# A change to a kernel

A Trainium2 kernel in Tile. Each change is traced through the code before it is run; then its result is given, and at the end why.

## The inputs

From the reference program:

~~~python
D_MODEL = 2048
BATCH = 1
SEQ = 256
DEPTH = 1
ATTN_WIDTH = D_MODEL // 2
CONV_WIDTH = D_MODEL - ATTN_WIDTH
HEAD_DIM = 128
N_HEADS = ATTN_WIDTH // HEAD_DIM
IN_COLS = 3 * ATTN_WIDTH + 2 * CONV_WIDTH
BLOCK = 256
TOP_BLOCKS = 3
Q_CHUNK = 16
CONV_K = 31
N_BUCKETS = 32
MAX_DISTANCE = 128
N_GROUPS = 4
EXPERTS_PER_GROUP = 8
N_EXPERTS = N_GROUPS * EXPERTS_PER_GROUP
EXPERT_TOP_K = 2
D_EXPERT = 256
PLE_DIM = 256
ALPHA = (2 * DEPTH) ** 0.25
BETA = (8 * DEPTH) ** -0.25
LN_EPS = 1e-5
kernel_name = "hymba_moba_conformer_hmoe_deepnorm"
_drawn_inputs = setup_inputs
def setup_inputs(seed: int = 0) -> dict:
    key = jax.random.key(seed)
    ks = jax.random.split(key, 24)
    f32 = jnp.float32
    nrm = lambda k, shape, s: jax.random.normal(k, shape, f32) * s
    return {
        "x": nrm(ks[0], (BATCH, SEQ, D_MODEL), 1.0),
        "p": nrm(ks[1], (DEPTH, BATCH, SEQ, PLE_DIM), 1.0),
        "w_in": nrm(ks[2], (DEPTH, D_MODEL, IN_COLS), D_MODEL ** -0.5),
        "conv_w": nrm(ks[3], (DEPTH, CONV_K, CONV_WIDTH), CONV_K ** -0.5),
        "conv_b": nrm(ks[4], (DEPTH, CONV_WIDTH), 0.02),
        "conv_ln_g": 1.0 + nrm(ks[5], (DEPTH, CONV_WIDTH), 0.02),
        "conv_ln_b": nrm(ks[6], (DEPTH, CONV_WIDTH), 0.02),
        "w_out": nrm(ks[7], (DEPTH, ATTN_WIDTH + CONV_WIDTH, D_MODEL), BETA * D_MODEL ** -0.5),
        "rel_bias": nrm(ks[8], (N_BUCKETS, N_HEADS), 0.5),
        "ln1_g": 1.0 + nrm(ks[9], (DEPTH, D_MODEL), 0.02),
        "ln1_b": nrm(ks[10], (DEPTH, D_MODEL), 0.02),
        "router_g_w": nrm(ks[11], (DEPTH, D_MODEL, N_GROUPS), D_MODEL ** -0.5),
        "router_g_b": nrm(ks[12], (DEPTH, N_GROUPS), 0.01),
        "router_e_w": nrm(ks[13], (DEPTH, D_MODEL, N_EXPERTS), D_MODEL ** -0.5),
        "router_e_b": nrm(ks[14], (DEPTH, N_EXPERTS), 0.01),
        "expert_w_gu": nrm(ks[15], (DEPTH, N_EXPERTS, D_MODEL, 2 * D_EXPERT), D_MODEL ** -0.5),
        "expert_w_down": nrm(ks[16], (DEPTH, N_EXPERTS, D_EXPERT, D_MODEL), BETA * D_EXPERT ** -0.5),
        "ln2_g": 1.0 + nrm(ks[17], (DEPTH, D_MODEL), 0.02),
        "ln2_b": nrm(ks[18], (DEPTH, D_MODEL), 0.02),
        "ple_w": nrm(ks[19], (DEPTH, PLE_DIM, D_MODEL), 0.5 * PLE_DIM ** -0.5),
        "ple_gate_w": nrm(ks[20], (DEPTH, D_MODEL, D_MODEL), D_MODEL ** -0.5),
    }
def setup_inputs(seed=0):
    import zlib
    import numpy as np
    out = dict(_drawn_inputs(seed))
    spreads = {}
    factors = {'conv_b': 3.532,
     'conv_ln_g': 6.003,
     'conv_ln_b': 5.896,
     'router_g_b': 6.491,
     'router_e_b': 5.383,
     'ln2_g': 2.909,
     'ln2_b': 2.928}
    for name, (base, spread) in spreads.items():
        noise = np.random.default_rng([zlib.crc32(name.encode()), seed]).standard_normal(out[name].shape)
        drawn = base * np.exp(spread * noise) if base else spread * noise
        out[name] = __import__('jax').numpy.asarray(drawn.astype(out[name].dtype))
    for name, factor in factors.items():
        out[name] = (out[name] * factor).astype(out[name].dtype)
    return out
~~~

## The kernel

This version passes the check below. Parts that the changes do not touch are left out, as marked.

~~~python
from contextlib import ExitStack, contextmanager
from itertools import product
import numpy as np
import concourse.bass as bass
import concourse.tile as tile
from concourse import mybir
from concourse._compat import with_exitstack
F32 = mybir.dt.float32
F32R = mybir.dt.float32r
I32 = mybir.dt.int32
AF = mybir.ActivationFunctionType
ALU = mybir.AluOpType
AX = mybir.AxisListType
SP = mybir.EngineType.SP
P = 128
T = 256
NT = 2
D = 2048
KT = D // P
# ... lines 20 to 22 left out
NE = 32
EPG = 8
NG = 4
CH = 512
NCH = D // CH
NB = 32
EPS = 1e-5
ALPHA = 2.0 ** 0.25
# ... lines 31 to 37 stand in the diff
AFF_LATE = 300
WOUT = ((0, (0, 1)), (1, (0, 1)), (2, (0, 1)), (0, (2, 3)), (1, (2, 3)), (2, (2, 3)), (3, (0, 1, 2, 3)))
TAPS = 1.6
# ... lines 41 to 46 stand in the diff
OSB = 4
WARM = (0, 20)
SCB = 3
UB = 6
PTB = 1
WSB = 3
def _t5_bucket(n):
    n = np.maximum(n, 0)
# ... lines 55 to 59 left out
def _constants():
    cols, where = [], {}
    def put(name, a):
# ... lines 63 to 65 left out
        cols.append(full)
# ... lines 67 to 93 left out
_SMALLS = (("convw", CT * CONV_K), ("convb", CT), ("clng", CT), ("clnb", CT), ("relb", NH),
           ("rw", KT * 36), ("rb", 36), ("g1c", KT), ("b1c", KT), ("g2c", KT), ("b2c", KT), ("pT", 2 * T))
# ... lines 96 to 103 left out
def tile_trunk(ctx, tc, xT, x, smalls, consts, win_m, win_v, wout, lnrows,
               gu, dn, plew, wgate, out):
    nc = tc.nc
    PE, ACT, DVE, POOL = nc.tensor, nc.scalar, nc.vector, nc.gpsimd
    @contextmanager
    def later(off):
        p = tc.cur_priority
        tc.cur_priority = p + off
        yield
        tc.cur_priority = p
    base = ctx.enter_context(tc.tile_pool(name="base", bufs=1))
    ringp = ctx.enter_context(tc.tile_pool(name="ring", bufs=RING))
    ps = ctx.enter_context(tc.tile_pool(name="ps", bufs=1, space=bass.MemoryType.PSUM))
    dram = ctx.enter_context(tc.tile_pool(name="dram", bufs=1, space=bass.MemoryType.DRAM))
    wsp = ctx.enter_context(tc.tile_pool(name="ws", bufs=WSB))
    rp = ctx.enter_context(tc.tile_pool(name="rp", bufs=1, side="right"))
    NC1 = _CE
    cst = base.tile([P, NC1], F32, name="cst")
# ... lines 122 to 129 stand in the diff
    def C(name):
        o, n = _CW[name]
        return cst[:, o:o + n] if o < NC1 else cst2[:, o - NC1:o - NC1 + n]
    def S_(name):
        o, n = _SW[name]
# ... lines 135 to 142 stand in the diff
        ACT.copy(h, src)
        return DVE.tensor_tensor(l, src, h.bitcast(F32), op=ALU.subtract)
    taps = []
    due, turn = [0.0], [0]
    rate = [TAPS]
    def step():
        turn[0] = 1 - turn[0]
        i = turn[0] if len(taps) > 1 else 0
        if next(taps[i], taps) is taps:
            taps.pop(i)
    def fill(ins):
        due[0] = min(due[0] + rate[0], 4 * rate[0]) if taps else 0.0
        with tc.issue_after(ins.ins):
# ... lines 156 to 158 left out
    def wsplit(src, name):
        h = wsp.tile([P, CH], F32R, tag="wh", name=f"{name}h")
        l = wsp.tile([P, CH], F32R, tag="wl", name=f"{name}l")
        fill(split(src, h, l))
        return h, l
    @contextmanager
    def in_order():
        traced = nc.cur_bb.bb.instructions
        mark = traced[-1]
        yield
# ... lines 169 to 178 left out
    def tok(t):
        return slice(t * P, (t + 1) * P)
    def mm_tok(outs, xh_, xl_, wh, wl, first, last):
        for t, o in enumerate(outs):
            PE.matmul(o, xh_(t), wh, start=first, stop=False)
            PE.matmul(o, xl_(t), wh, start=False, stop=False)
        for t, o in enumerate(outs):
            PE.matmul(o, xh_(t), wl, start=False, stop=last)
    def mm_last(outs, xh_, xl_, items):
        for t, o in enumerate(outs):
            for i, (kt, wh, wl) in enumerate(items):
                PE.matmul(o, xh_(kt, t), wh, start=False, stop=False)
                PE.matmul(o, xl_(kt, t), wh, start=False, stop=False)
                PE.matmul(o, xh_(kt, t), wl, start=False, stop=i == len(items) - 1)
    def warm(n, name):
        if n:
            o = pst([P, CH], f"warm{name}", "x")
            for _ in range(n):
                PE.matmul(o[:, :P], C("ident"), C("ident"), start=True, stop=True)
    def rstd_of(var, r, tmp, n):
        ACT.activation(r, var, AF.Sqrt, bias=epsc, scale=1.0)
        DVE.tensor_scalar(tmp, var, EPS, None, op0=ALU.add)
        DVE.reciprocal(r, r)
        if n is None:
            DVE.tensor_tensor(tmp, tmp, r, op=ALU.mult)
            DVE.tensor_tensor(tmp, tmp, r, op=ALU.mult)
        else:
            for t in range(n):
                c = slice(t, t + 1)
                DVE.scalar_tensor_tensor(tmp[:, c], r[:, c], r[:, c], tmp[:, c], op0=ALU.mult, op1=ALU.mult)
        DVE.tensor_scalar(tmp, tmp, -0.5, 1.5, op0=ALU.mult, op1=ALU.add)
        DVE.tensor_tensor(r, r, tmp, op=ALU.mult)
    wa0 = ringp.tile([P, D], F32, tag="ring", name="wa0")
    wg0 = ringp.tile([P, D], F32, tag="ring", name="wg0")
    xstage = [ringp.tile([P, D], F32, tag="ring", name=f"xT{i}") for i in range(2)]
    for q in range(4):
        qs, hs = slice(q * CH, (q + 1) * CH), slice(q % 2 * 1024, (q % 2 + 1) * 1024)
        nc.sync.dma_start(wa0[:, qs], win_m[24, :, qs])
        nc.sync.dma_start(xstage[q // 2][:, hs], xT[q // 2, :, hs])
        nc.sync.dma_start(wg0[:, qs], win_m[32, :, qs])
    xh = [ap.tile([P, 8, T], F32R, name=f"xh{i}") for i in range(2)]
    xl = [ap.tile([P, 8, T], F32R, name=f"xl{i}") for i in range(2)]
    def x_split(q):
        i = q // 2
        for k in range(q % 2 * 4, q % 2 * 4 + 4, XS):
            ks = slice(k, k + XS)
# ... lines 225 to 232 stand in the diff
            before(hf)
        for k in range(4):
            kt = hf * 4 + k
            a, b = X(kt)
            PE.matmul(o, wh[:, k * P:(k + 1) * P], a, start=kt == 0, stop=False)
            PE.matmul(o, wh[:, k * P:(k + 1) * P], b, start=False, stop=False)
        for k in range(4):
            kt = hf * 4 + k
            PE.matmul(o, wl[:, k * P:(k + 1) * P], X(kt)[0], start=False, stop=kt == KT - 1)
    def projT(m, name, between=(), w=None):
        w = w or load(win_m[m], f"w{name}")
# ... lines 244 to 267 left out
    def running(total, each, c):
        if c == 1:
            yield DVE.tensor_tensor(total, each[0], each[1], op=ALU.add)
        elif c > 1:
            yield DVE.tensor_tensor(total, total, each[c], op=ALU.add)
    for c in range(CT):
# ... lines 274 to 276 left out
        else:
# ... lines 278 to 281 left out
            wa1 = load(win_m[25], "wa1")
# ... lines 283 to 290 left out
        def convolve(c, u, y):
            for k in range(1, CONV_K):
                yield DVE.scalar_tensor_tensor(y, u[:, k:k + T], cw[:, c, k:k + 1], y, op0=ALU.mult, op1=ALU.add)
            yield from running(ysum, [yall[:, i] for i in range(CT)], c)
        taps.append(convolve(c, u, y))
# ... lines 296 to 301 left out
    for c in range(2):
        o = [pst([P, CH], f"pv{c}{t}", "g") for t in range(NT)]
        for g in range(4):
            w = load(win_v[c, g], f"wv{c}{g}")
            for k in range(4):
                kt = g * 4 + k
                wh, wl = wsplit(w[:, k * CH:(k + 1) * CH], f"wsv{c}{kt}")
                a, b = X(kt)
                mm_tok(o, lambda t: a[:, tok(t)], lambda t: b[:, tok(t)], wh, wl, kt == 0, kt == KT - 1)
        for t in range(NT):
            ACT.copy(v[t][:, c * CH:(c + 1) * CH], o[t])
    def conv_norm():
# ... lines 314 to 316 left out
        for c in range(CT):
            yield DVE.tensor_tensor(yall[:, c], yall[:, c], mean, op=ALU.subtract)
            ACT.activation(sq[c], yall[:, c], AF.Square)
            yield from running(ysum, sq, c)
# ... lines 321 to 324 left out
        with tc.issue_after(last_exp[0].ins):
            rstd_of(cvar, crs, ctmp, None)
        yield
        for c in range(CT):
            yield DVE.tensor_tensor(yall[:, c], yall[:, c], crs, op=ALU.mult)
            cs = ap.tile([P, T], F32, tag="sg", bufs=2, name=f"cs{c}")
            with tc.issue_after(last_exp[0].ins):
                last_swish[:] = [
                    ACT.activation(cs, yall[:, c], AF.Silu, bias=S_("clnb")[:, c:c + 1], scale=S_("clng")[:, c:c + 1])]
            yield split(cs, mixh[NH + c], mixl[NH + c])
    last_exp = []
    class Head:
# ... lines 337 to 363 left out
        def values(self):
            h = self.h
            av = pst([P, CH], f"av{h}", "d")[:, :T]
            hs = slice(h * P, (h + 1) * P)
            PE.matmul(av, v[0][:, hs], self.pt[:, 0:T], start=True, stop=False)
            PE.matmul(av[:, P:], v[1][:, hs], self.pt[:, T:], start=False, stop=True)
            split(av, mixh[h], mixl[h])
# ... lines 371 to 388 left out
    def after(first, then):
        for g in first:
            yield from g
        yield from then
# ... lines 393 to 403 left out
    def router_setup():
        nc.sync.dma_start(rw, smalls[:, _SE:_SE + _RN])
        for i, rows in enumerate((lng, lnb)):
            for c in range(NCH):
                nc.sync.dma_start(rows[c], lnrows[i:i + 1, c * CH:(c + 1) * CH].to_broadcast([P, CH]))
                scaled = ACT.mul(rows[c], rows[c], ALPHA)
        with tc.issue_after(scaled.ins):
            ACT.activation(dum, epsc, AF.Sqrt)
        rw3 = R_("rw").rearrange("p (k n) -> p k n", k=KT)
        gW = rw3
        bW = bp.tile([P, KT, 36], F32, name="bW")
        DVE.tensor_tensor(bW, rw3, R_("b1c").unsqueeze(2).to_broadcast([P, KT, 36]), op=ALU.mult)
        DVE.tensor_tensor(gW, rw3, R_("g1c").unsqueeze(2).to_broadcast([P, KT, 36]), op=ALU.mult)
# ... lines 417 to 426 left out
    outs, kept, held = {}, [], []
    for c, gs in WOUT:
        if c not in outs:
            outs[c] = [pst([P, CH], f"po{c}{t}", "d" if c == 2 else "g") for t in range(NT)]
        for g in gs:
            if g == 2:
                drain()
            w = load(wout[c, g], f"wo{c}{g}")
            for k in range(4):
                kt = g * 4 + k
                wh, wl = wsplit(w[:, k * CH:(k + 1) * CH], f"wso{c}{kt}")
                if c == 3 and kt >= KT - WSB:
                    held.append((kt, wh, wl))
                else:
                    mm_tok(outs[c], lambda t: mixh[kt][:, tok(t)], lambda t: mixl[kt][:, tok(t)], wh, wl,
                           kt == 0, kt == KT - 1)
        if held:
            mm_last(outs[c], lambda kt, t: mixh[kt][:, tok(t)], lambda kt, t: mixl[kt][:, tok(t)], held)
        if gs[-1] < 3:
            continue
        if c == 0:
            stA.close()
            sp = stS.enter_context(tc.tile_pool(name="sp", bufs=1))
            bp = stB.enter_context(tc.tile_pool(name="bp", bufs=1))
            rw = bp.tile([P, _RN], F32, name="rw")
            lng = [sp.tile([P, CH], F32, tag="Yh", bufs=4, name=f"lng{c}") for c in range(NCH)]
# ... lines 453 to 458 stand in the diff
            stats(z[t], st1[t], c)
        zT = [sp.tile([P, 2, T], F32, tag="XT", bufs=XTB, name=f"zT{c}{j}") for j in range(2)]
        for j in range(2):
            tp = pst([P, 2, T], f"zp{c}{j}", "x")
            for k, t in product(range(2), range(NT)):
                kt = c * 4 + 2 * j + k
                PE.transpose(tp[:, k, tok(t)], z[t][:, kt * P:(kt + 1) * P], C("ident"))
            (DVE.tensor_copy if c == 3 and j == 1 else ACT.copy)(zT[j], tp)
        kept.append((c, zT))
        if c < 2:
            continue
        if c == 2:
            lgp = [pst([P, CH], f"lgp{t}", "d")[:, :36] for t in range(NT)]
        for t, (c, zT), k in product(range(NT), kept, range(4)):
# ... lines 473 to 480 stand in the diff
            DVE.bn_aggr(mv[:, t], sts[t])
        r = pool.tile([P, NT], F32, name=f"r{name}")
        tmp = pool.tile([P, NT], F32, name=f"rt{name}")
        rstd_of(mv[:, :, 1], r, tmp, NT)
# ... lines 485 to 499 stand in the diff
            ACT.activation(z[t][:, cs], z[t][:, cs], AF.Identity, bias=mvr[t][2], scale=mvr[t][1])
    def turned(c, norm):
        tps_ = []
        for j in range(2):
            tp = pst([P, 2, T], f"tr{norm}{c}{j}", "x")
            for k in range(2):
                kt = c * 4 + j * 2 + k
                for t in range(NT):
                    PE.transpose(tp[:, k, t * P:(t + 1) * P], z[t][:, kt * P:(kt + 1) * P], C("ident"))
            tps_.append(tp)
        return tps_
    def hidden(c, tps_, pool, tag, bufs, norm):
        tmps = []
        for j, tp in enumerate(tps_):
            tmp = pool.tile([P, 2, T], F32, tag=tag, bufs=bufs, name=f"tm{norm}{c}{j}")
            for k in range(2):
                kt = c * 4 + j * 2 + k
                g_, b_ = (gbc[:, 2 * norm + i, kt:kt + 1] for i in range(2))
                if j:
                    DVE.tensor_scalar(tmp[:, k], tp[:, k], g_, b_, op0=ALU.mult, op1=ALU.add)
                else:
                    ACT.activation(tmp[:, k], tp[:, k], AF.Identity, bias=b_, scale=g_)
# ... lines 522 to 532 stand in the diff
            DVE.tensor_tensor(z[t][:, cs], z[t][:, cs], lng[c], op=ALU.mult)
            DVE.tensor_tensor(z[t][:, cs], z[t][:, cs], lnb[c], op=ALU.add)
    order = rp.tile([1, NE], I32, name="order")
    comb = rp.tile([P, NT, NE], F32, name="comb")
    def sources(src):
        kind, i = src
        if kind == "static":
            gs = [gu[i, g] for g in range(4)]
            ds_ = [dn[i, k] for k in range(2)]
        else:
            e = nc.values_load(order[0:1, i:i + 1], engines=[SP], min_val=0, max_val=NE - 1,
                               skip_runtime_bounds_check_because="an expert's index from a permutation")
            gs = [gu[bass.ds(e, 1), g].rearrange("o p f -> (o p) f") for g in range(4)]
            ds_ = [dn[bass.ds(e, 1), k].rearrange("o p f -> (o p) f") for k in range(2)]
        return f"{kind[0]}{i}", gs, ds_
    def down_at(k, n):
        o = k * 1024 + n % 2 * CH
        return slice(o, o + CH)
    last_silu = []
    def activate(nat, w, name):
        at = rp.tile([P, T], F32, tag="at", bufs=2, name=f"at{name}")
        last_silu[:] = [ACT.activation(at, nat[:, :T], AF.Silu)]
        DVE.scalar_tensor_tensor(at, at, w, nat[:, T:], op0=ALU.mult, op1=ALU.mult)
        return at
    class Dense:
        def __init__(self, src, cw_):
            self.cw_ = cw_
# ... lines 560 to 567 stand in the diff
            if kt // 4 not in self.gp:
                self.fetch(kt // 4)
            k = kt % 4
            self.ws[kt] = wsplit(self.gp[kt // 4][:, k * CH:(k + 1) * CH], f"wsg{self.name}{kt}")
        def mm(self, kt):
# ... lines 573 to 582 stand in the diff
                    self.prep(kt)
# ... lines 584 to 589 stand in the diff
            ah = rp.tile([P, 2, T], F32R, tag="dah", name=f"dah{name}")
            al = rp.tile([P, 2, T], F32R, tag="dal", name=f"dal{name}")
            for t in range(NT):
                at = activate(self.F[t], self.cw_(t), f"{name}{t}")
                tp = pst([P, 2, P], f"dtp{name}{t}", "x")
                for k in range(2):
                    PE.transpose(tp[:, k], at[:, k * P:(k + 1) * P], C("ident"))
                split(tp, ah[:, :, t * P:(t + 1) * P], al[:, :, t * P:(t + 1) * P])
            if not hasattr(self, "dp"):
                self.fetch_down()
            dp = self.dp
            for n in range(NCH):
                cs = slice(n * CH, (n + 1) * CH)
                o = [pst([P, CH], f"do{name}{n}{t}", "g") for t in range(NT)]
                for k in range(2):
                    wh, wl = wsplit(dp[n // 2][:, down_at(k, n)], f"wsd{name}{n}{k}")
                    mm_tok(o, lambda t: ah[:, k, tok(t)], lambda t: al[:, k, tok(t)], wh, wl, k == 0, k == 1)
                for t in range(NT):
                    DVE.tensor_tensor(z[t][:, cs], z[t][:, cs], o[t], op=ALU.add)
                if n == 1:
# ... lines 610 to 617 stand in the diff
    perm = bp.tile([NE, NE], F32, name="perm")
    sc = rp.tile([P, 2, NT, NE], F32, name="sc")
    poss = sc[:, 0]
    combs = sc[:, 1]
    def selection():
        G_ = lg[:, :, 0:NG]
        E_ = lg[:, :, NG:]
        off = rt("off", 36)
# ... lines 626 to 673 left out
    def places(pg_, rr, ka, kx, Aas):
# ... lines 675 to 687 left out
        last = DVE.tensor_tensor(comb, comb, cmb2, op=ALU.add)
        tps = pst([P, CH], "tps", "d")
        for t in range(NT):
            PE.transpose(tps[:NE, t * P:(t + 1) * P], pm[:, t], C("ident"))
            PE.transpose(tps[:NE, T + t * P:T + (t + 1) * P], comb[:, t], C("ident"))
        tsb = bp.tile([NE, 2 * T], F32, name="tsb")
        ACT.copy(tsb, tps[:NE])
        srt = pst([P, 2, NT, NE], "srt", "d")
        for i in range(2):
            for t in range(NT):
# ... lines 698 to 704 stand in the diff
            W = P + 64 if G == 4 else P
            io = C("iota1")[:, :M].unsqueeze(1).to_broadcast([P, G, M])
            Sw = sp.tile([P, NT, P], F32, tag="Sw", name=f"Sw{name}{b}")
            for t in range(NT):
                DVE.tensor_tensor(
                    S[:, t, b, :P].rearrange("p (g m) -> p g m", g=G), io,
                    poss[:, t, r0:r0 + G].unsqueeze(2).to_broadcast([P, G, M]), op=ALU.is_equal)
                if G == 4:
                    DVE.tensor_copy(S[:, t, b, P:W], S[:, t, b, :W - P].bitcast(F32))
                DVE.tensor_tensor(
                    Sw[:, t].rearrange("p (g m) -> p g m", g=G),
                    S[:, t, b, :P].bitcast(F32).rearrange("p (g m) -> p g m", g=G),
                    combs[:, t, r0:r0 + G].unsqueeze(2).to_broadcast([P, G, M]), op=ALU.mult)
            wp = pst([P, 2], f"wp{name}{b}", "x")
            for t in range(NT):
                PE.matmul(wp[:, 0:1], Sw[:, t], C("ones")[:, 0:1], start=t == 0, stop=t == 1)
            w = sp.tile([P, 1], F32, tag="w", bufs=4, name=f"w{name}{b}")
            ACT.copy(w, wp[:, 0:1])
            info.append((r0, M, w, S, f"{name}{b}"))
        yield
        for q in range(8):
            xp = pst([P, 2, T], f"xp{name}{q}", "x")
# ... lines 727 to 737 stand in the diff
            ACT.activation(xs[:, 0], xp[:, 0], AF.Identity, bias=gbc[:, 1, kt:kt + 1], scale=gbc[:, 0, kt:kt + 1])
            kt += 1
            DVE.tensor_scalar(xs[:, 1], xp[:, 1], gbc[:, 0, kt:kt + 1], gbc[:, 1, kt:kt + 1],
                              op0=ALU.mult, op1=ALU.add)
            XT.append(xs)
# ... lines 743 to 749 stand in the diff
    odi, dmi, *picked = selection()
    with tc.issue_after(odi.ins), tc.issue_after(dmi.ins):
# ... lines 752 to 759 stand in the diff
    cp = stC.enter_context(tc.tile_pool(name="cp", bufs=1))
# ... lines 761 to 769 stand in the diff
        G = P // M
        st = {128: None, 64: "st64", 32: "st32"}[M]
        srcs = [sources(("rank", r0 + e)) for e in range(G)]
        folds = []
        for e in range(G):
            _, gs, _ = srcs[e]
            s0 = b * P + e * M
            pg = pst([P, CH], f"pg{name}{e}", "g")
            for g in range(4):
                gp = load(gs[g], f"gu{name}{e}{g}")
                for k in range(4):
                    kt = g * 4 + k
                    j = kt % G
                    PE.matmul(pg[j * M:(j + 1) * M], XT[kt // 2][:, kt % 2, s0:s0 + M],
                              gp[:, k * CH:(k + 1) * CH],
                              start=kt < G, stop=kt >= KT - G, tile_position=(0, j * M) if G > 1 else None)
                yield
            if G > 1:
                pgs = cp.tile([P, CH], F32, tag="pgs", bufs=4, name=f"pgs{name}{e}")
                ACT.copy(pgs, pg)
                folds.append(pgs)
# ... lines 791 to 797 left out
        at = activate(nat, w, name)
# ... lines 799 to 804 left out
        for n in range(2 if G == 4 else 1):
            tp = pst([P, CH], f"stp{name}{n}", "x")[:, :T]
            for t in range(NT):
                PE.transpose(tp[:, t * P:(t + 1) * P], S[:, t, b, n * 64:n * 64 + P].bitcast(F32), C("ident"))
            sct = cp.tile([P, T], F32R, tag="sct", bufs=SCB, name=f"sct{name}{n}")
            ACT.copy(sct, tp)
            tabs.append(sct)
# ... lines 812 to 814 left out
        for hf in range(2):
            ns = (2 * hf, 2 * hf + 1)
            closing = done and hf == 1
            if closing:
                for n, t in product(ns, range(NT)):
# ... lines 820 to 822 left out
            Yh = {n: sp.tile([P, CH], F32R, tag="Yh", bufs=4, name=f"Yh{name}{n}") for n in ns}
            Yl = {n: sp.tile([P, CH], F32R, tag="Yl", bufs=4, name=f"Yl{name}{n}") for n in ns}
            for e0 in range(0, G, two):
# ... lines 826 to 828 left out
                for e in es:
                    src = srcs[e][2][hf]
                    if final:
                        dp[e] = ringp.tile([P, D], F32, tag="ring", name=f"dn{name}{e}{hf}")
                        v, sv = (a.rearrange("p (k f) -> p k f", k=2) for a in (dp[e], src))
                        for n in range(2):
                            cs = slice(n * CH, (n + 1) * CH)
                            nc.sync.dma_start(v[:, :, cs], sv[:, :, cs])
                    else:
                        dp[e] = load(src, f"dn{name}{e}{hf}")
# ... lines 839 to 845 left out
                for e in es:
                    yield
            if closing:
                with in_order():
                    for n in ns:
                        split(dps[n], Yh[n], Yl[n])
                        sct = tabs[n % 2 if G == 4 else 0]
                        for t in range(NT):
                            PE.matmul(sums[t, n], sct[:, tok(t)], Yh[n], start=False, stop=False)
                        for t in range(NT):
                            PE.matmul(sums[t, n], sct[:, tok(t)], Yl[n], start=False, stop=True)
                    for n, t in product(ns, range(NT)):
# ... lines 858 to 860 left out
            for n in ns:
                split(dps[n], Yh[n], Yl[n])
            for n in ns:
                for t in range(NT):
                    o = pst([P, CH], f"so{name}{n}{t}", "x")
                    ts_ = slice(t * P, (t + 1) * P)
                    sct = tabs[n % 2 if G == 4 else 0]
                    with tc.issue_after(mmi.ins):
                        PE.matmul(o, sct[:, ts_], Yh[n], start=True, stop=False)
                        PE.matmul(o, sct[:, ts_], Yl[n], start=False, stop=True)
                    zs = z[t][:, n * CH:(n + 1) * CH]
                    DVE.tensor_tensor(zs, zs, o, op=ALU.add)
                    if done:
                        done(t, n)
    st2 = [rp.tile([P, NCH, 6], F32, name=f"st2{t}") for t in range(NT)]
    def done(t, c):
# ... lines 877 to 883 stand in the diff
        pT = pool.tile([P, 2, T], F32, name="pT")
        o_ = _SW["pT"][0]
        nc.sync.dma_start(pT, smalls[:, o_:o_ + 2 * T].rearrange("p (k t) -> p k t", k=2))
        pw = [load(plew[k], f"pw{k}") for k in range(2)]
        ple.extend(pool.tile([P, D], F32, name=f"ple{t}") for t in range(NT))
        yield
        for c in range(NCH):
            cs = slice(c * CH, (c + 1) * CH)
            for t in range(NT):
                pl = pst([P, CH], f"pl{c}{t}", "g")
                for k in range(2):
                    PE.matmul(pl, pT[:, k, t * P:(t + 1) * P], pw[k][:, cs], start=k == 0, stop=k == 1)
                ACT.copy(ple[t][:, cs], pl)
            yield
    nxt, coming = [first], [iter(())]
    for i, (b0, b1, side) in enumerate(PAIRS):
        info, XT = nxt[0]
        def ahead():
            if i + 1 < len(PAIRS):
                info, XT = [], []
                nxt[0] = info, XT
                coming[0] = gather_steps(PAIRS[i + 1][:2], f"p{i + 1}", info, XT)
        def gathering(n):
            for _ in range(n):
                next(coming[0], None)
        last = done if i == len(PAIRS) - 1 else None
        if last:
            stH.close()
            gp_ = ctx.enter_context(tc.tile_pool(name="gp", bufs=1, side="right"))
            sd = embedding(gp_)
        s0 = block(info[0], XT, 0, ahead if b0[1] == 32 else None, last if b0[1] == 32 else None)
        s1 = block(info[1], XT, 1, None if b0[1] == 32 else ahead, None if b0[1] == 32 else last)
# ... lines 916 to 921 stand in the diff
                m += 1
# ... lines 923 to 938 stand in the diff
            for st_ in (s0, s1):
                for _ in st_:
                    gathering(GS[1])
                    n += 1
                    if n % 4 == 2:
                        next(sd, None)
        for _ in sd:
            pass
        gathering(9)
    stC.close()
    stS.close()
    dp_ = ctx.enter_context(tc.tile_pool(name="dp", bufs=1))
    wgp = {g: load(wgate[0, g], f"wg0{g}") for g in (2, 3, 0, 1)}
    g2 = gp_.tile([P, D], F32, name="g2")
    b2 = dp_.tile([P, D], F32, name="b2")
# ... lines 954 to 961 stand in the diff
        ACT.activation(z[0][:, ps_], src[0], AF.Identity, bias=mvr[0][2], scale=mvr[0][1])
        DVE.tensor_scalar(z[1][:, ps_], src[1], mvr[1][0], mvr[1][1], op0=ALU.subtract, op1=ALU.mult)
    def turned2(p):
        tp = pst([P, 2, T], f"trH{p}", "x")
        for k, t in product(range(2), range(NT)):
            kt = 2 * p + k
            PE.transpose(tp[:, k, tok(t)], z[t][:, kt * P:(kt + 1) * P], C("ident"))
        return tp
    def hidden2(p, i, tp):
        tmp = dp_.tile([P, 2, T], F32, tag="tmH", bufs=TMB, name=f"tmH{p}")
        for k in range(2):
            kt = 2 * p + k
            g_, b_ = (gbc[:, 2 + j, kt:kt + 1] for j in range(2))
            if i % 2:
# ... lines 976 to 982 stand in the diff
        gates[kt] = h, l
    def gate_prep(kt):
        if kt not in gates:
            gate_high(kt)
        h, l = gates[kt]
# ... lines 988 to 994 stand in the diff
    pairs = (4, 5, 6, 7, 0, 1, 2, 3)
    order2 = [2 * p + k for p in pairs for k in range(2)]
    NP = len(pairs)
    with in_order():
        for kt in order2[:3]:
            gate_high(kt)
        mvr = norm_stats(st2, dp_, "n2")
        normed(pairs[0])
        normed(pairs[1])
        kt0 = order2[0]
        gate_prep(kt0)
        tps_ = []
        for k in range(2):
            tp = pst([P, T], f"trF{k}", "x")
            for t in range(NT):
                PE.transpose(tp[:, tok(t)], z[t][:, (kt0 + k) * P:(kt0 + k + 1) * P], C("ident"))
            tps_.append(tp)
        tmp = dp_.tile([P, 2, T], F32, tag="tmH", bufs=TMB, name="tmHF")
        ga, ba, gb_, bb = (gbc[:, 2 + j, kt0 + k:kt0 + k + 1] for k in range(2) for j in range(2))
# ... lines 1014 to 1020 stand in the diff
        for i in range(NP):
            gate_mm(order2[2 * i])
            if i == 0:
                turns[1] = turned2(pairs[1])
            if i + 1 < NP:
                hidden2(pairs[i + 1], i + 1, turns.pop(i + 1))
                gate_prep(order2[2 * i + 2])
            if i and i + 2 < NP:
                turns[i + 2] = turned2(pairs[i + 2])
            gate_mm(order2[2 * i + 1])
            if not i:
                turns[2] = turned2(pairs[2])
            if i + 1 < NP:
                gate_prep(order2[2 * i + 3])
            if i + 3 < NP:
                normed(pairs[i + 3])
    def affine(c):
        cs = slice(c * CH, (c + 1) * CH)
        for rows, op in ((g2, ALU.mult), (b2, ALU.add)):
            for t in range(NT):
                yield DVE.tensor_tensor(z[t][:, cs], z[t][:, cs], rows[:, cs], op=op)
    def gated(c, o, n):
        for t in range(NT):
            for h in range(n):
                w = CH // n
                cs, os = slice(c * CH + h * w, c * CH + (h + 1) * w), slice(h * w, (h + 1) * w)
                sg = dp_.tile([P, w], F32, tag=f"osg{n}", bufs=OSB, name=f"osg{c}{t}{h}")
                ACT.activation(sg, o[t][:, os], AF.Sigmoid)
                yield DVE.tensor_tensor(sg, sg, ple[t][:, cs], op=ALU.mult)
                yield DVE.tensor_tensor(sg, sg, z[t][:, cs], op=ALU.add)
                nc.sync.dma_start(out[t * P:(t + 1) * P, cs], sg)
    rate[0] = 1.0
    taps.append(affine(0))
    for c in range(1, NCH):
        taps += [affine(c), gated(c - 1, o, 1)]
        o = [pst([P, CH], f"pe{c}{t}", "g") for t in range(NT)]
        held = []
        for kt in range(KT):
            if kt % 4 == 0:
                w = load(wgate[c, kt // 4], f"wg{c}{kt // 4}")
            k = kt % 4
            wh, wl = wsplit(w[:, k * CH:(k + 1) * CH], f"wse{c}{kt}")
# ... lines 1063 to 1071 stand in the diff
    f = lambda a: np.ascontiguousarray(np.asarray(a))
    a = {k: np.asarray(v) for k, v in i.items()}
    xx = a["x"][0]
    w = a["w_in"][0]
    d = {}
    d["xT"] = f(xx.T.reshape(2, 8, P, T).transpose(0, 2, 1, 3).reshape(2, P, D))
    d["x"] = f(xx)
    sm = np.zeros((P, _SN), np.float32)
# ... lines 1080 to 1087 left out
    put("rw", rw.reshape(KT, P, 36).transpose(1, 0, 2))
    put("rb", np.concatenate([a["router_g_b"][0], a["router_e_b"][0]])[None])
    put("g1c", a["ln1_g"][0].reshape(KT, P).T)
    put("b1c", a["ln1_b"][0].reshape(KT, P).T)
    put("g2c", a["ln2_g"][0].reshape(KT, P).T)
    put("b2c", a["ln2_b"][0].reshape(KT, P).T)
# ... lines 1094 to 1097 left out
    d["win_m"] = f(w.reshape(KT, P, 40, P).transpose(2, 1, 0, 3).reshape(40, P, D))
    def chunks(m, nc_):
        return f(m.reshape(4, 4, P, nc_, CH).transpose(3, 0, 2, 1, 4).reshape(nc_, 4, P, D))
    d["win_v"] = chunks(w[:, 2048:3072], 2)
    d["wout"] = chunks(a["w_out"][0], NCH)
    d["lnrows"] = f(np.stack([a["ln1_g"][0], a["ln1_b"][0], a["ln2_g"][0], a["ln2_b"][0]]))
    d["gu"] = f(a["expert_w_gu"][0].reshape(NE, 4, 4, P, CH).transpose(0, 1, 3, 2, 4).reshape(NE, 4, P, D))
    d["dn"] = f(a["expert_w_down"][0].reshape(NE, 2, P, 2, 1024).transpose(0, 3, 2, 1, 4).reshape(NE, 2, P, D))
    d["plew"] = f(a["ple_w"][0].reshape(2, P, D))
    d["wgate"] = chunks(a["ple_gate_w"][0], NCH)
    return d
def kernel(**inputs):
    import concourse.bacc as _bacc
    import concourse.tile as _tile
    from concourse.bass_utils import run_bass_kernel_spmd as _run
    nc = _bacc.Bacc("TRN2", target_bir_lowering=False, num_devices=1)
    arrays, args = {}, []
    for name, a in _layout(inputs).items():
        arrays[f"in_{name}_dram"] = a
        args.append(nc.dram_tensor(f"in_{name}_dram", a.shape, mybir.dt.from_np(a.dtype), kind="ExternalInput").ap())
    o = nc.dram_tensor("out_0_dram", (T, D), F32, kind="ExternalOutput").ap()
# ... lines 1119 to 1121 left out
    return r.results[0]["out_0_dram"].reshape(1, T, D)
~~~

## The check

Each version is built for the chip and then run in the instruction-level simulator with its race detector on. The run must end, and the outputs must be finite and agree with the reference within bounds. A version can fail by a data race, a semaphore race, a deadlock, NaN or inf, wrong values, a read of memory that it has not written, or a refusal by the build. The simulator fills memory that was never written with NaN and refuses most reads of bytes that still belong to an earlier tile. Tile gives a tile its slot at its first write; tiles of one tag take their slots in the order in which the code first writes them, while other ready work may be reordered; a deadlock over slots is found when the kernel is built. The race detector takes semaphore waits and drains, with what follows from them, as order. Queue order serves between TensorE's matmuls and transposes, except in the row-tile case below; on another engine it does not order a compute instruction's write after an earlier compute instruction's read, whatever the distance. It also counts as data races, when nothing orders them, two engines on one PSUM bank and 32-partition quadrant, reads included; two matmuls from different row tiles of one tiling mode into one bank and quadrant; and two Pool instructions in which different Q7 cores both read or both write the same 16 partitions, the cores being counted from each operand's start partition. A wait on an engine's compute instruction covers its earlier compute instructions. Most reads of SBUF or PSUM bytes last written under another tensor's name are refused, padding included.

## Change 1, to the kernel above

~~~diff
--- before.py
+++ after.py
@@ -31,7 +31,7 @@
 SCALE = P ** -0.5
 RING = 7
 RESIDENT = 0
-AHEAD = 3
+AHEAD = 1
 PAIRS = (((15, 32), (3, 128), "resident"), ((7, 64), (9, 64), 0), ((19, 32), (4, 128), 1),
          ((11, 64), (13, 64), None), ((23, 32), (5, 128), 2), ((27, 32), (6, 128), None))
 HID_LATE = 0
@@ -41,6 +41,7 @@
 STEPS = 2.5
 XS = 1
 DENSE_EVERY = 4
+FIRST_EVERY = 2
 GS = (2, 2)
 XTB = 8
 TMB = 3
@@ -122,8 +123,8 @@
     z = [base.tile([P, D], F32, name=f"z{t}") for t in range(NT)]
     epsc = base.tile([P, 1], F32, name="epsc")
     DVE.memset(epsc, EPS)
-    stM, stA, stB, stS = (ExitStack() for _ in range(4))
-    mp = stM.enter_context(tc.tile_pool(name="mp", bufs=1, side="right"))
+    stA, stB, stS, stH = (ExitStack() for _ in range(4))
+    mp = ctx.enter_context(tc.tile_pool(name="mp", bufs=1, side="right"))
     ap = stA.enter_context(tc.tile_pool(name="ap", bufs=1))
     cst2 = ap.tile([P, _CONST.shape[1] - NC1], F32, name="cst2")
     sml = ap.tile([P, _SE], F32, name="sml")
@@ -135,8 +136,8 @@
         return sml[:, o:o + n]
     def pst(shape, name, tag):
         return ps.tile(shape, F32, tag=tag, bufs={"g": 4, "d": 2, "x": 2}[tag], name=name)
-    def load(src, name):
-        t = ringp.tile([P, D], F32, tag="ring", name=name)
+    def load(src, name, into=None):
+        t = into or ringp.tile([P, D], F32, tag="ring", name=name)
         nc.sync.dma_start(t, src)
         return t
     def split(src, h, l):
@@ -225,8 +226,10 @@
             split(xstage[i].rearrange("p (k t) -> p k t", k=8)[:, ks], xh[i][:, ks], xl[i][:, ks])
     def X(kt):
         return xh[kt // 8][:, kt % 8], xl[kt // 8][:, kt % 8]
-    mixh = [mp.tile([P, T], F32R, name=f"mixh{i}") for i in range(KT)]
-    mixl = [mp.tile([P, T], F32R, name=f"mixl{i}") for i in range(KT)]
+    def halves(name):
+        return [[mp.tile([P, 2, T], F32R, tag=f"{i}{p}", name=f"{name}{i}{p}") for p in range(KT // 2)] for i in "hl"]
+    mixes = halves("mix")
+    mixh, mixl = ([m[i // 2][:, i % 2] for i in range(KT)] for m in mixes)
     def quarter(o, w, hf, name, before=None):
         wh, wl = wsplit(w[:, hf * CH:(hf + 1) * CH], f"ws{name}{hf}")
         if before:
@@ -453,6 +456,7 @@
             lnb = [sp.tile([P, CH], F32, tag="Yl", bufs=4, name=f"lnb{c}") for c in range(NCH)]
             st1 = [bp.tile([P, NCH, 6], F32, name=f"st1{t}") for t in range(NT)]
             gW, gb = router_setup()
+            hhp = stH.enter_context(tc.tile_pool(name="hhp", bufs=1, side="right"))
         for t in range(NT):
             cs = slice(c * CH, (c + 1) * CH)
             DVE.scalar_tensor_tensor(z[t][:, cs], z[t][:, cs], ALPHA, outs[c][t], op0=ALU.mult, op1=ALU.add)
@@ -473,8 +477,6 @@
             kt = c * 4 + k
             PE.matmul(lgp[t], zT[k // 2][:, k % 2, tok(t)], gW[:, kt], start=kt == 0, stop=kt == KT - 1)
         kept = []
-    stM.close()
-    hp = ctx.enter_context(tc.tile_pool(name="hp", bufs=1, side="right"))
     def norm_stats(sts, pool, name):
         mv = pool.tile([P, NT, 2], F32, name=f"mv{name}")
         for t in range(NT):
@@ -485,15 +487,13 @@
         nmr = pool.tile([P, NT], F32, name=f"nmr{name}")
         DVE.scalar_tensor_tensor(nmr, mv[:, :, 0], -1.0, r, op0=ALU.mult, op1=ALU.mult)
         return [(mv[:, t, 0:1], r[:, t:t + 1], nmr[:, t:t + 1]) for t in range(NT)]
-    hTh = hp.tile([P, KT, T], F32R, name="hTh")
-    hTl = hp.tile([P, KT, T], F32R, name="hTl")
-    stH = ExitStack()
-    hhp = stH.enter_context(tc.tile_pool(name="hhp", bufs=1, side="right"))
-    hh = [hhp.tile([P, D], F32R, name=f"hh{t}") for t in range(NT)]
-    hl = [hhp.tile([P, D], F32R, name=f"hl{t}") for t in range(NT)]
+    hTh, hTl = halves("hT")
+    hh, hl = [], []
     gbc = rp.tile([P, 4, KT], F32, name="gbc")
     for i, n in enumerate(("g1c", "b1c", "g2c", "b2c")):
         DVE.tensor_copy(gbc[:, i], R_(n))
+    def hT(a, kt):
+        return lambda t: a[kt // 2][:, kt % 2, tok(t)]
     def first_norm(c):
         cs = slice(c * CH, (c + 1) * CH)
         for t in range(NT):
@@ -522,11 +522,16 @@
             tmps.append(tmp)
         for j, tmp in enumerate(tmps):
             kt = c * 4 + j * 2
-            split(tmp, hTh[:, kt:kt + 2], hTl[:, kt:kt + 2])
-    def first_split(c):
-        cs = slice(c * CH, (c + 1) * CH)
-        for t in range(NT):
+            split(tmp, hTh[kt // 2], hTl[kt // 2])
+    def first_split():
+        for t in range(NT):
+            hh.append(hhp.tile([P, D], F32R, tag="hh", bufs=4, name=f"hh{t}"))
+            hl.append(hhp.tile([P, D], F32R, tag="hh", bufs=4, name=f"hl{t}"))
+        for c, t in product(range(NCH), range(NT)):
+            cs = slice(c * CH, (c + 1) * CH)
             split(z[t][:, cs], hh[t][:, cs], hl[t][:, cs])
+            if c % 2 and t:
+                yield
     def first_affine(c):
         cs = slice(c * CH, (c + 1) * CH)
         for t in range(NT):
@@ -560,8 +565,8 @@
             self.name, self.gs, self.ds_ = sources(src)
             self.gp, self.ws = {}, {}
             self.at = 0
-        def fetch(self, g):
-            self.gp[g] = load(self.gs[g], f"gu{self.name}{g}")
+        def fetch(self, g, into=None):
+            self.gp[g] = load(self.gs[g], f"gu{self.name}{g}", into)
         def fetch_down(self):
             self.dp = [load(self.ds_[k], f"dn{self.name}{k}") for k in range(2)]
         def prep(self, kt):
@@ -573,10 +578,10 @@
             if kt == 0:
                 self.F = [pst([P, CH], f"F{self.name}_{t}", "g") for t in range(NT)]
             wh, wl = self.ws.pop(kt)
-            mm_tok(self.F, lambda t: hTh[:, kt, tok(t)], lambda t: hTl[:, kt, tok(t)], wh, wl,
+            mm_tok(self.F, hT(hTh, kt), hT(hTl, kt), wh, wl,
                    kt == 0, kt == KT - 1)
             self.at = kt + 1
-        def steps(self):
+        def first_half(self):
             while self.at < KT:
                 kt = self.at
                 if kt not in self.ws:
@@ -584,6 +589,8 @@
                 self.mm(kt)
                 if self.at % 4 == 0:
                     yield
+        def steps(self):
+            yield from self.first_half()
             yield from self.down()
         def down(self):
             name = self.name
@@ -610,8 +617,10 @@
                     yield
             yield
     resident = Dense(("static", RESIDENT), lambda t: comb[:, t, RESIDENT:RESIDENT + 1])
-    for g in range(AHEAD):
-        resident.fetch(g)
+    for g in range(4):
+        resident.fetch(g, hhp.tile([P, D], F32, tag="hh", bufs=4, name=f"pre{g}"))
+    if AHEAD:
+        resident.fetch_down()
     def rt(name, n):
         return bp.tile([P, NT, n], F32, name=name)
     lg = rt("lg", 36)
@@ -698,7 +707,7 @@
                 PE.matmul(srt[:, i, t], tsb[:, i * T + t * P:i * T + (t + 1) * P], perm, start=True, stop=True)
         DVE.tensor_copy(sc, srt)
         return last
-    def gather_steps(blocks, name, info, XT):
+    def gather_steps(blocks, name, info, XT, whole=False):
         S = sp.tile([P, NT, 2, 192], F32R, tag="S", bufs=1, name=f"S{name}")
         for b, (r0, M) in enumerate(blocks):
             G = P // M
@@ -727,11 +736,12 @@
             for k in range(2):
                 kt = q * 2 + k
                 i = 0
+                parts = (z,) if whole else (hh, hl)
                 for t in range(NT):
-                    for hx in (hh, hl):
-                        PE.matmul(xp[:, k].rearrange("p (b s) -> p b s", b=2),
-                                  hx[t][:, kt * P:(kt + 1) * P], S[:, t, :, :P],
-                                  start=i == 0, stop=i == 3)
+                    for hx in parts:
+                        sel = S[:, t, :, :P]
+                        PE.matmul(xp[:, k].rearrange("p (b s) -> p b s", b=2), hx[t][:, kt * P:(kt + 1) * P],
+                                  sel.bitcast(F32) if whole else sel, start=i == 0, stop=i == 2 * len(parts) - 1)
                         i += 1
             xs = sp.tile([P, 2, T], F32, tag="XT", bufs=XTB, name=f"XT{name}{q}")
             kt = 2 * q
@@ -743,7 +753,7 @@
             yield
     def gather(blocks, name):
         info, XT = [], []
-        for _ in gather_steps(blocks, name, info, XT):
+        for _ in gather_steps(blocks, name, info, XT, True):
             pass
         return info, XT
     mvr = norm_stats(st1, bp, "n1")
@@ -752,8 +762,6 @@
         weighed = places(*picked)
     for c in range(NCH):
         first_norm(c)
-        with tc.issue_after(weighed.ins):
-            first_split(c)
     first = gather(PAIRS[0][:2], "p0")
     stB.close()
     stC = ExitStack()
@@ -761,9 +769,14 @@
     with later(HID_LATE):
         for c in range(NCH):
             hidden(c, turned(c, 0), cp, "pgs", 4, 0)
-    with later(AFF_LATE):
+    def settled():
+        yield from resident.first_half()
+        yield from first_split()
         for c in range(NCH):
             first_affine(c)
+            if c % 2:
+                yield
+        yield from resident.down()
     sums = {}
     def block(info, XT, b, before_down=None, done=None):
         r0, M, w, S, name = info
@@ -877,7 +890,7 @@
         stats(z[t], st2[t], c)
     def dense(side):
         if side == "resident":
-            return resident.steps()
+            return settled()
         return Dense(("rank", side), lambda t: combs[:, t, side:side + 1]).steps()
     ple = []
     def embedding(pool):
@@ -916,6 +929,7 @@
         if not last:
             sd = dense(side) if side is not None else iter(())
         if b0[1] == 32:
+            every = FIRST_EVERY if side == "resident" else DENSE_EVERY
             m = 0
             for n in range(16):
                 next(s0)
@@ -923,16 +937,16 @@
                 for _ in range((n + 1) * 6 // 16 - n * 6 // 16):
                     next(s1)
                     m += 1
-                if m >= DENSE_EVERY:
-                    m -= DENSE_EVERY
+                if m >= every:
+                    m -= every
                     next(sd, None)
             for _ in s1:
                 pass
             for _ in s0:
                 gathering(GS[0])
                 m += 1
-                if m >= DENSE_EVERY:
-                    m -= DENSE_EVERY
+                if m >= every:
+                    m -= every
                     next(sd, None)
         else:
             n = 0
@@ -954,8 +968,6 @@
     nc.sync.dma_start(g2, lnrows[2:3].to_broadcast([P, D]))
     nc.sync.dma_start(b2, lnrows[3:4].to_broadcast([P, D]))
     gates = {}
-    def hT(a):
-        return lambda t: a[:, tok(t)]
     def normed(p):
         ps_, n, o_ = slice(p * 256, (p + 1) * 256), p // 2, p % 2 * 256
         src = [sums[t, n][:, o_:o_ + 256] if (t, n) in sums else z[t][:, ps_] for t in range(NT)]
@@ -976,7 +988,7 @@
                 DVE.tensor_scalar(tmp[:, k], tp[:, k], g_, b_, op0=ALU.mult, op1=ALU.add)
             else:
                 ACT.activation(tmp[:, k], tp[:, k], AF.Identity, bias=b_, scale=g_)
-        split(tmp, hTh[:, 2 * p:2 * p + 2], hTl[:, 2 * p:2 * p + 2])
+        split(tmp, hTh[p], hTl[p])
     def gate_high(kt):
         h, l = (wsp.tile([P, CH], F32R, tag=f"w{i}", name=f"wse0{kt}{i}") for i in "hl")
         ACT.copy(h, wgp[kt // 4][:, kt % 4 * CH:(kt % 4 + 1) * CH])
@@ -988,7 +1000,7 @@
         DVE.tensor_tensor(l, wgp[kt // 4][:, kt % 4 * CH:(kt % 4 + 1) * CH], h.bitcast(F32), op=ALU.subtract)
     def gate_mm(kt):
         wh, wl = gates.pop(kt)
-        mm_tok(o, hT(hTh[:, kt]), hT(hTl[:, kt]), wh, wl, kt == order2[0], kt == order2[-1])
+        mm_tok(o, hT(hTh, kt), hT(hTl, kt), wh, wl, kt == order2[0], kt == order2[-1])
     with tc.issue_after(last_silu[0].ins):
         ACT.activation(dum, epsc, AF.Sqrt)
     o = [pst([P, CH], f"pe0{t}", "d") for t in range(NT)]
@@ -1014,7 +1026,7 @@
         ACT.activation(tmp[:, 0], tps_[0], AF.Identity, bias=ba, scale=ga)
         DVE.tensor_scalar(tmp[:, 1], tps_[1], gb_, bb, op0=ALU.mult, op1=ALU.add)
         for k in range(2):
-            split(tmp[:, k], hTh[:, kt0 + k], hTl[:, kt0 + k])
+            split(tmp[:, k], hTh[kt0 // 2][:, k], hTl[kt0 // 2][:, k])
         gate_prep(order2[1])
         normed(pairs[2])
         turns = {}
@@ -1063,9 +1075,9 @@
             if c == NCH - 1 and kt >= KT - WSB:
                 held.append((kt, wh, wl))
             else:
-                mm_tok(o, hT(hTh[:, kt]), hT(hTl[:, kt]), wh, wl, kt == 0, kt == KT - 1)
+                mm_tok(o, hT(hTh, kt), hT(hTl, kt), wh, wl, kt == 0, kt == KT - 1)
         drain()
-    mm_last(o, lambda kt, t: hTh[:, kt, tok(t)], lambda kt, t: hTl[:, kt, tok(t)], held)
+    mm_last(o, lambda kt, t: hT(hTh, kt)(t), lambda kt, t: hT(hTl, kt)(t), held)
     for _ in gated(NCH - 1, o, 2):
         pass
 def _layout(i):
~~~

### Trace

1. The hunks, in order.
   - `AHEAD` 3→1; new `FIRST_EVERY = 2`.
   - `stM` goes and `stH` is created early; `mp` moves to `ctx`, right side.
   - `load` and `fetch` gain `into`.
   - `halves` makes 16 tags `h0..h7`, `l0..l7` of [P,2,T], used once for mix and once for hT.
   - `hhp` opens at c == 0 of the WOUT loop; the `stM.close()`/`hp` block goes.
   - `first_split` becomes a generator over tag `hh`, bufs=4.
   - `Dense` is divided into `first_half` and `down`; four gate tiles are prefetched into tag `hh`, and `fetch_down` runs early into `ring`.
   - `gather_steps` gains `whole`, reading z directly.
   - `settled()` runs first half, split, affine, down. The issue-after around the split and `later(AFF_LATE)` go.
   - The first pair advances `sd` every 2 units. hT indexing is rewritten at its users.

2. Space and stack. On the right, `rp`, `mp`, `hhp` open in that order. `stH.close()` removes the top one before `gp` opens, so the order is stack-like. `mp` is 16 tags × 2 KiB = 32 KiB, the same as the 32 mix tiles of 1 KiB before. `hhp` is 4 × 8 KiB = 32 KiB, as before. Earlier hp 32 + hhp 32 stood beside `sp` and `bp`; now mp 32 + hhp 32 stand beside them, only from an earlier moment, after `stA.close()`. The `ap` phase still has only `mp`. There is no growth.

3. The shared tags. Can hTh0 take the bytes of mixh0 too soon? hTh0 is first written in `hidden` by `split(tmp, hTh[kt // 2], hTl[kt // 2])`, traced after the whole WOUT loop, whose `mm_tok` and `mm_last` are the last readers of mix. Each tag has one slot, and the mix tile has no later reader, so the release precedes the write. Indices: c=0,j=0 gives tile 0; c=2,j=1 gives kt=10, tile 5; c=3,j=1 gives kt=14, tile 7. Every tile is written across both halves. In the second norm, `hTh[kt0 // 2][:, k]` with kt0=8 is tile 4, and `hidden2` uses tile p for kt=2p, 2p+1. The reader `a[kt // 2][:, kt % 2, tok(t)]` matches both.

4. `t = into or ringp.tile(...)`: could the truth value of a tile fail? `w = w or load(...)` in `projT` already uses a tile object that way, and each `pre` tile goes in with shape [P, D], the same as the DMA source. Closed.

5. Tag `hh`. First writes are pre0..pre3 by DMA, then hh0, hl0, hh1, hl1 by `split` in c=0 with t=0 then t=1. That is the order of the tile calls. The later four need pre0..pre3 released, whose readers are the `wsplit` calls of kt 0–15 in `first_half`, all traced ahead of `first_split`. Those need the `wh`/`wl` slots, freed by `mm`, which needs hT and two `g` banks. None of this needs hh, so no cycle shows.

6. Timing of `settled` against the blocks, by hand. m grows by 1 at each n, plus 1 at n = 2, 5, 7, 10, 13, 15, where s1 advances. `sd` is advanced at n=1, 2, 4, 5 (four quarters of `first_half`), n=7 and 8 (the two halves of `first_split`), n=10 and 11 (affine columns 0–1, then 2–3), n=13, 14, 15 (`down`). That is 11 calls.

7. Does a block add to z before the split and affine have been traced? s1 has G=1: its first four steps are gate loads at n=2, 5, 7, 10. The fifth, at n=13, runs to the yield inside hf=0. The sixth, at n=15, reaches `DVE.tensor_tensor(zs, zs, o, op=ALU.add)`. The affine ended at n=11 and the split at n=8. s0 spends 16 steps on gates (4 experts × 4), so its scatter comes after the loop. `resident.down` adds from n=13, also after the affine. The values keep the order norm, snapshot, affine, additions. The margin before s1's scatter is four loop trips.

8. Who fills hh before the next gather? `ahead` is passed to s0 as `before_down`, which its position after the gate section puts at step 17, in the `for _ in s0` loop. In the first pair `gathering` runs only there and, as `gathering(9)`, after the loops. By then both lists have two entries and all 2048 columns are written. Gathers of later pairs read the same snapshots, and the last gather has ended by `gathering(9)`, before `stH.close()`.

9. Gather p0 has `whole=True`, when hh is still empty. `parts = (z,)`, so lists are not indexed. i is 0 and 1; start at 0, stop at 1 = 2·1−1. Without whole, stop is at 3. Operands: z is F32 and `sel.bitcast(F32)` is F32, so dtypes agree; the output is 256 columns within a bank. z holds the normed, pre-affine values, which `gbc` then scales when XT is made, the same quantity as hh + hl.

10. The rows lng and lnb occupy tags `Yh` and `Yl`, 4 slots each, and their readers moved into the pair loop. Does a Y tile need a slot before the affine is traced? s1 calls `sp.tile` for Yh in its fifth step, n=13, and first writes it at n=15; `first_affine(3)` is at n=11. The affine itself needs z alone, whose earlier readers (gather p0, `turned`, `first_split`) need no Y slot. No circular wait.

11. Ring. dn0 and dn1 stay in 2 of the 7 slots until `resident.down` at n=13 and beyond. The gate loads in between are used by the matmuls traced with them, leaving 5 slots to circulate. Since the resident gate weights are outside the ring, `first_half` asks for none. `hasattr(self, "dp")` now finds them, so no second load happens.

12. PSUM tag `g`, 4 banks. F0 and F1 are live from n=1 until the `activate` calls of n=13; s0 and s1 each hold one pg. That makes 4. When s0 starts pg1 at n=4, pg0 frees through `ACT.copy(pgs, pg)`, which asks for no bank. Around n=13 the tags of s1's down outputs are left out. If they are `g`, a bank frees through F's activates, which need only finished gate matmuls. `do` tiles then wait on s1's outputs, which the `split` at n=15 reads into Y tiles already free. No wait turns back on itself in the printed lines.

13. Removed `issue_after(weighed.ins)` and `later(AFF_LATE)`: both shape order or priority only. The read-after-write on z, between the norms and splits, and the write-after-read before the affine are tracked accesses of one tile, so their waits remain. New engines and memories: the splits are ACT and DVE SBUF work, and the DMA goes to SBUF.

14. Weighing. No race, stale read, unwritten read or slot cycle follows from the printed lines. The riskiest new access is the read-modify-write of z by s1's scatter, now traced after a generator-driven affine; the count in step 7 closes it, with `every = FIRST_EVERY` giving eight advances by n=11. The residual doubt lies in left-out lines that use `resident` or the `g` banks. The forecast is that the version passes.

Verdict before the run: it passes the check (chance of passing: 86 in 100).

### Result

The version passed the check.

## Why change 1 passed

A near version deadlocked:

~~~text
DeadlockException: Deadlock detected!
Tile Sp1_4875 (needed by I-4877, InstTensorTensor from kernel.py::717) is waiting for a slot of tag 'S' of pool 'sp' (bufs=1); all of that tag's slots are held by Sp0_4262.
Tile wsds011h_5152 (needed by I-5154, InstTensorCopy from kernel.py::143) is waiting for a slot of tag 'wh' of pool 'ws' (bufs=3); all of that tag's slots are held by wsds000h_5118, wsds001h_5128, wsds010h_5142.
Tile Yhp010_4746 (needed by I-4780, InstTensorCopy from kernel.py::143) is waiting for a slot of tag 'Yh' of pool 'sp' (bufs=4); all of that tag's slots are held by lng0_3627, lng1_3628, lng2_3629, lng3_3630.
[cut]
~~~

From that version to this one:

~~~diff
--- before.py
+++ after.py
@@ -42,4 +42,5 @@
 XS = 1
 DENSE_EVERY = 4
+FIRST_EVERY = 2
 GS = (2, 2)
 XTB = 8
@@ -929,4 +930,5 @@
             sd = dense(side) if side is not None else iter(())
         if b0[1] == 32:
+            every = FIRST_EVERY if side == "resident" else DENSE_EVERY
             m = 0
             for n in range(16):
@@ -936,6 +938,6 @@
                     next(s1)
                     m += 1
-                if m >= DENSE_EVERY:
-                    m -= DENSE_EVERY
+                if m >= every:
+                    m -= every
                     next(sd, None)
             for _ in s1:
@@ -944,6 +946,6 @@
                 gathering(GS[0])
                 m += 1
-                if m >= DENSE_EVERY:
-                    m -= DENSE_EVERY
+                if m >= every:
+                    m -= every
                     next(sd, None)
         else:
~~~

The place most easily broken is tag `Yh` of pool `sp`: four slots, all taken by `lng` rows whose last readers are the `first_affine` calls, now inside `settled()`. Block s1 first writes a `Yh` tile in its sixth step, at n=15. Rule, from the message and Tile's slot order: those writes get slots only if the old tiles' last readers can run without them.

With `FIRST_EVERY = 2`, `sd` advances at n=1, 2, 4, 5, 7, 8, 10, 11, 13, 14, 15. Four calls finish `first_half`, two the split, and the calls at n=10 and n=11 trace all four affines. The line `every = FIRST_EVERY if side == "resident" else DENSE_EVERY` puts them ahead of s1's scatter.

At 4, the advances come at n=2, 5, 8, 11, 14: four quarters and half of the split. The scatter at n=15 is then traced first. Its `DVE.tensor_tensor(zs, zs, o, op=ALU.add)` needs `Yh`, and so do the hf=1 additions traced right after it in `for _ in s1`, while the later affines, which would free the rows, must each follow the addition to the same columns of z. The message shows this: `Yhp010_4746` waits, with `lng0_3627` to `lng3_3630` holding every slot. The waits on `S` and `wh` are likely consequences.

The build gave no program there, so nothing reached a chip; the values that order would give were not run.

The trace in hindsight. The forecast was right. Steps 6, 7 and 10 decided it: the count of 11 advances recomputes exactly, and step 10 sets `first_affine(3)` at n=11 against the first `Yh` write at n=15. Step 10 is false in "The affine itself needs z alone": it also reads `lng[c]` and `lnb[c]`, and those reads are what keep the four slots held. Step 14 ranked the z addition as riskiest; the near run broke on the `Yh` slots, with the same count closing both. Step 8 places `before_down` by position, and step 12 leaves the tags of s1's down outputs open; both rest on left-out lines. The pass settles that neither deadlocks in this version.

To carry over. When the last readers of tiles that hold every slot of a tag are moved into a generator, count its advances and check that those readers are traced before any write that itself needs a new tile of that tag and that they would otherwise have to follow.
